# A change to a kernel

A Trainium2 kernel in raw Bass. Each change is traced through the code before it is run; then its result is given, and at the end why.

## The inputs

From the reference program:

~~~python
D_MODEL = 1024
BATCH = 1
SEQ = 1024
DEPTH = 1
DEC_BATCH = 8
DEC_SEQ = 4
PAST_LEN = 4096
PAGE_SIZE = 128
C_CONV = D_MODEL
CONV_WIDTH = 31
N_HEADS = 8
QK_NOPE = 128
QK_ROPE = 64
V_DIM = 128
Q_LORA = 384
KV_LORA = 256
ROPE_THETA = 10000.0
Q_BLOCK = 128
ATTN_SCALE = (QK_NOPE + QK_ROPE) ** -0.5
D_FF = 2816
FFN_CONV_WIDTH = 3
DN_ALPHA = (2.0 * DEPTH) ** 0.25
DN_BETA = (8.0 * DEPTH) ** -0.25
LN_EPS = 1e-5
RMS_EPS = 1e-6
SPLIT_Q = 2 * C_CONV
SPLIT_KV = SPLIT_Q + Q_LORA
SPLIT_KR = SPLIT_KV + KV_LORA
SPLIT_GATE = SPLIT_KR + QK_ROPE
IN_WIDTH = SPLIT_GATE + 2 * D_MODEL
POOL_NUM, POOL_DEN = 5, 4
kernel_name = 'hybrid_conformer_mla_convffn_deepnorm_step'
~~~

The reference program's inputs, by name, type and shape:

~~~text
x_prompt: float32 [1, 1024, 1024]
x_sample: float32 [8, 4, 1024]
cache_kv_latent: float32 [1, 320, 128, 256]
cache_k_rope: float32 [1, 320, 128, 64]
state_conv: float32 [1, 8, 30, 1024]
state_ffn_conv: float32 [1, 8, 2, 5632]
page_table: int32 [8, 32]
w_in: float32 [1, 1024, 4800]
b_in: float32 [1, 4800]
conv_dw_w: float32 [1, 31, 1024]
conv_dw_b: float32 [1, 1024]
conv_ln_g: float32 [1, 1024]
conv_ln_b: float32 [1, 1024]
w_conv_out: float32 [1, 1024, 1024]
q_norm_g: float32 [1, 384]
w_uq: float32 [1, 384, 1536]
kv_norm_g: float32 [1, 256]
w_uk: float32 [1, 256, 8, 128]
w_uv: float32 [1, 256, 8, 128]
w_mla_out: float32 [1, 1024, 1024]
w_mix_out: float32 [1, 1024, 1024]
ln1_g: float32 [1, 1024]
ln1_b: float32 [1, 1024]
w_up: float32 [1, 1024, 5632]
ffn_dw_w: float32 [1, 3, 5632]
ffn_dw_b: float32 [1, 5632]
w_down: float32 [1, 2816, 1024]
ln2_g: float32 [1, 1024]
ln2_b: float32 [1, 1024]
~~~

## The kernel

This version passes the check below. Parts that the changes do not touch are left out, as marked.

~~~python
from contextlib import ExitStack
import numpy as np
import concourse.bass as bass
from concourse import mybir
F32 = mybir.dt.float32
F32R = mybir.dt.float32r
BF16 = mybir.dt.bfloat16
I32 = mybir.dt.int32
ALU = mybir.AluOpType
ACT = mybir.ActivationFunctionType
AX = mybir.AxisListType
P = 128
D = 1024
S = 1024
NB, NT = 8, 4
NS = NB * NT
T = S + NS
CW = 31
FW = 3
H = 8
DN, DR, DV = 128, 64, 128
QL, KL = 384, 256
# ... lines 23 to 25 left out
SCALE = (DN + DR) ** -0.5
# ... lines 27 to 30 left out
C_KR = C_KV + KL
C_G = C_KR + DR
NEG = -1.0e30
MT = D // P
CH = T // 3
# ... lines 36 to 39 left out
V_A, V_GL, V_Q, V_KV, V_KR = 0, 8, 16, 19, 21
V_GA, V_GB, V_CB, V_LG, V_LB, V_QG, V_KG, V_FB = 22, 30, 38, 46, 54, 62, 65, 67
# ... lines 42 to 44 left out
def program(nc, A, O):
    ctx = ExitStack()
    with ctx:
        base0 = (nc.sbuf_base + 63) // 64 * 64
        top = nc.sbuf_usable_end
        def at(name, shape, dt, off):
            size = int(np.prod(shape[1:])) * (2 if dt == BF16 else 4)
            assert base0 + off + size <= top, (name, base0 + off + size, top)
            return nc.alloc_sbuf_tensor_at(name, shape, dt, offset=base0 + off)
        def sem(name):
            return ctx.enter_context(nc.semaphore(name))
        ident = at("ident", [P, P], F32, 0)
# ... lines 57 to 65 left out
        R0 = 4480
# ... lines 67 to 73 left out
        N3 = N2 + 2 * H
# ... lines 75 to 92 left out
        Z = R1 + 4 * XB
# ... lines 94 to 109 left out
        ps6 = ctx.enter_context(nc.psum_tensor("ps6", [P, 6, 512], F32))
        psx = [ps6[:, 0:3, :], ps6[:, 3:6, :]]
        pst = ctx.enter_context(nc.psum_tensor("pst", [P, 2, 512], F32))
        def acc(j):
            return psx[j % 2][:, :, 0:CH]
        def dram(name, shape):
            return nc.dram_tensor(name, shape, F32, kind="Internal").ap()
# ... lines 117 to 127 left out
        X0 = R1
# ... lines 129 to 158 left out
        qsr = at("qsr", [P, H, NS], F32, Z + 26112)
        cnr = at("cnr", [NS, KL], F32, Z + 27136)
        mnew = at("mnew", [H * NT, NB, NS], F32, Z + 28160)
        cnT = at("cnT", [P, 2, NS], F32, Z + 29184)
        krT = at("krT", [P, NS], F32, Z + 29440)
# ... lines 164 to 168 left out
        rinv = at("rinv", [P, 8], F32, Z + 29856)
        HT = H * NT
# ... lines 171 to 179 stand in the diff
        qlr = at("qlr", [P, 2, KL], F32, A0 + 40960)
        selb = at("selb", [P, NB, HT], F32, A0 + 40960)
# ... lines 182 to 188 stand in the diff
        lsg = at("lsg", [P, 2, NB], F32, A0 + 50688)
        ltg = at("ltg", [P, NB], F32, A0 + 50752)
        fac = at("fac", [P, NB], F32, A0 + 50816)
        nmb = at("nmb", [NB, HT], F32, A0 + 50880)
        dfb = at("dfb", [NB, 4, HT], F32, A0 + 51008)
        efb = at("efb", [NB, 4, HT], F32, A0 + 51520)
        tfb = at("tfb", [NB, 4, HT], F32, A0 + 52032)
        lfb = at("lfb", [NB, HT], F32, A0 + 52544)
        rfb = at("rfb", [NB, HT], F32, A0 + 52672)
        ffb = at("ffb", [NB, 4, HT], F32, A0 + 52800)
        qall = at("qall", [P, 3, NB, HT], F32, A0 + 55552)
        pn = at("pn", [NS, HT], F32, Z + 31904)
# ... lines 201 to 206 left out
        wuvp = at("wuvp", [P, 2, H * DV], F32, A0 + 16384)
# ... lines 208 to 306 left out
        free = [sem(f"acc_read_{n}") for n in "ab"]
# ... lines 308 to 335 left out
        qr_t = sem("q_rope_terms")
# ... lines 337 to 351 left out
        wuv_in = sem("w_uv_in")
        c_in_q = [[sem(f"cache{j}_in{g}") for g in range(4)] for j in range(2)]
        k_in = [sem(f"cache_rope_in{g}") for g in range(4)]
        ql_t = sem("w_uk_or_sample_down_parts_in_psum")
        ql_r = sem("w_uk_or_sample_down_parts_read")
        ql_p = sem("q_latent_done")
# ... lines 358 to 365 stand in the diff
        nw_done = sem("new_scores_done")
# ... lines 367 to 373 stand in the diff
        cm_v = sem("combine_steps_vector")
        cm_a = sem("combine_steps_scalar")
# ... lines 376 to 462 left out
        w_in_v = A["w_in"].rearrange("l (k p) c -> p (l k) c", p=P)
        w_co_v = A["w_conv_out"].rearrange("l (k p) c -> p (l k) c", p=P)
        def slot3(t, n):
            return t[:, n % t.shape[1], :].rearrange("p (k c) -> p k c", c=P)
        def split(x):
            return x.rearrange("p (c n) -> p c n", n=CH)
# ... lines 469 to 476 stand in the diff
        CV = count("d p q a b v e f " + " ".join(f"u{k} n{k}" for k in range(MT)))
        CS = count(" ".join(f"sq{m}" for m in range(MT)) + " sd br0 br1 br2 " + " ".join(f"x{k}" for k in range(MT)))
# ... lines 479 to 492 left out
        T_ADD0, T_HI0, T_LO0 = (max(x.values()) for x in (VS, AS, GS))
        RR_IN0, F_IN0 = 16 * MT, [48, 32, 32, 32] + 4 * [8 * MT]
# ... lines 495 to 501 stand in the diff
        BN = {str(t): n for t, n in ((0, 2), (1, 4), (8, 6), (2, 8), (3, 10), (4, 15), (5, 16), (6, 17), (7, 18))}
        PA = count(" ".join(f"c11{t}" for t in range(TH)) + " u23 u20 u43 u21 u40 u22 u41 u42 "
                   + " ".join(f"c12{t}" for t in range(TH)) + " u30 u31 c220 u32 c221 u33 c222 c223 "
                   + " ".join(f"c21{t}" for t in range(TH)))
        p_bank = (pst[:, :, :], ps6[:, 0:2, :], ps6[:, 2:4, :], ps6[:, 4:6, :])
# ... lines 507 to 509 left out
        d_bank = ((ps6[:, 2, :], ps6[:, 3, :], ps6[:, 0, :], ps6[:, 1, :]),
                  (pst[:, 0, :], pst[:, 1, :], ps6[:, 4, :], ps6[:, 5, :]))
        d_tile = lambda e, t: d_bank[e % 2][t]
# ... lines 513 to 523 stand in the diff
        def score_block(i):
            n = (i + 1) * P
# ... lines 526 to 532 left out
        def _(sp):
# ... lines 534 to 536 left out
            for t in range(9):
# ... lines 538 to 543 left out
                if t < 8:
                    sp.dma_start(xrow[t % 4][:, :], A["x_prompt"][0, t * P:(t + 1) * P, :]).then_inc(x_in[t % 4], 16)
                else:
                    sp.dma_start(xrow[0][0:NS, :], A["x_sample"].rearrange("b t c -> (b t) c")).then_inc(x_in[0], 16)
                if t == 0:
                    sp.dma_start(ident[:, :], A["c_ident"]).then_inc(c_in, 16)
            row = lambda v: v.rearrange("l (r p) -> (l r) p", p=P)
            rows = [(0, row(A["b_in"][:, 0:C_KR])), (V_GA, row(A["b_in"][:, C_G:])),
# ... lines 552 to 556 left out
            for c, w, f in kr_parts:
                sp.dma_start(vrow[V_KR:V_KR + 1, c:c + w], A["b_in"][:, C_KR + f:C_KR + f + w]).then_inc(v_in, 16)
# ... lines 559 to 564 left out
            sp.dma_start(maskc[:, :], A["c_mask"]).then_inc(c2_in, 16)
            for t in (2, 3):
                load(t, w_in_v[:, :, gate_cols[t]:gate_cols[t] + P])
            sp.dma_start(wrow[:, :], A["w_mix_out"][0, 0:P, :]).then_inc(wr_in, 16)
# ... lines 569 to 580 left out
            for m in range(1, MT):
# ... lines 582 to 590 left out
                sp.dma_start(wrow[:, :], A["w_mix_out"][0, m * P:(m + 1) * P, :]).then_inc(wr_in, 16)
# ... lines 592 to 765 left out
            def y_store(t):
                n = tile_n(t)
                dst = O["y_p"][0, t * P:(t + 1) * P, :] if t < 8 else O["y_s"].rearrange("b t c -> (b t) c")
# ... lines 769 to 836 left out
        def _(act):
            def hi(n):
                act.wait_ge(raw_in[n % RAW], 16 * (n // RAW + 1))
                act.wait_ge(w_used, n + 1)
                nc.scalar.activation(whi[:, n % HL, :], wraw[:, n % RAW, :], ACT.Copy).then_inc(hi_done, 1)
# ... lines 842 to 876 left out
            for m in range(MT):
                s = m % 2
                past = lambda t: 1 if m >= CSUM and t % 2 == 0 else 0
                for t in range(4):
# ... lines 881 to 901 left out
                    elif t == 1:
                        if m == MT - 2:
                            act.wait_ge(ffn_out, TW_OUT)
                        nc.scalar.activation(split(sg[s][:, :]), acc(1), ACT.Sigmoid,
                                             bias=vec[:, m + V_GL:m + V_GL + 1]).then_inc(free[1], 1)
# ... lines 907 to 953 left out
            def swish(m):
# ... lines 955 to 957 left out
                step(f"x{m}", nc.scalar.activation(tmp[m % 2][:, :], u[:, m, :], ACT.Silu, scale=vec[:, V_LG + m:V_LG + m + 1],
                                                   bias=vec[:, V_LB + m:V_LB + m + 1]))
# ... lines 960 to 1083 left out
            def act_second_rope(h):
                act.wait_ge(proj_done, 2 * h + 1)
                for to, p0, n in ((0, DR, DR), (DR, DR + 32, 32), (DR + 32, DR, 32)):
                    ins = nc.scalar.activation(split(qrb[to:to + n, :]), psx[0][p0:p0 + n, :, 0:CH], ACT.Copy, scale=SCALE)
# ... lines 1088 to 1096 left out
            def act_exp_row(h, i):
# ... lines 1098 to 1100 left out
                nc.scalar.activation(prob_block(i, pbuf[i % 3][:, 0:n]), score_block(i), ACT.Exp, bias=nmx[:, i:i + 1],
                                     accum_out=rs[:, i:i + 1]).then_inc(free[i % 2], 1)
# ... lines 1103 to 1120 left out
            def act_head(h, s, more, i2):
# ... lines 1122 to 1153 left out
                else:
# ... lines 1155 to 1157 left out
                    for r in range(4):
                        act.wait_ge(ql_t, r + 1)
                        nc.scalar.activation(wukT[:, 2 * r:2 * r + 2, :, :].rearrange("p h k n -> p (h k n)"),
                                             psx[r // 2][:, r % 2, :], ACT.Copy).then_inc(ql_r, 1)
                act_out(h, 3)
            act.sem_inc(o_read, 2)
# ... lines 1164 to 1169 left out
            with act.Fori(0, H // 2 - 1) as i:
                for s in range(2):
                    act_head(2 * i + s, s, True, i)
# ... lines 1173 to 1228 stand in the diff
            act.wait_ge(cm_p, 3)
            nc.scalar.activation(olr[:, 0, :], psx[1][:, 0, 0:KL], ACT.Copy).then_inc(cm_a, 1)
            values_hi((MT - 1,), slice(EARLY, S))
            act.wait_ge(cm_p, 4)
            nc.scalar.activation(ol[:, 0, :, :].rearrange("p h (b t) -> p b h t", b=NB),
                                 pst[:, 0, 0:NB * HT].rearrange("p (b h t) -> p b h t", h=H, b=NB), ACT.Copy).then_inc(cm_a, 1)
# ... lines 1235 to 1247 left out
            def said(ins, sem_, name, table):
                told[name] = told.get(name, 0) + 1
                assert len(told) == table[name], name
                ins.then_inc(sem_, 1)
            def step(name, ins):
                said(ins, l1_s, name, AS)
            def square(m):
# ... lines 1255 to 1258 left out
                dst = tmp[m % 2] if m else stat
# ... lines 1260 to 1272 left out
            def biased(c, k, dst):
                return nc.scalar.activation(dst[:, k, part3(c)], res[:, k, part3(c)], ACT.Identity,
                                            bias=vec[:, V_L1B + k:V_L1B + k + 1])
# ... lines 1276 to 1308 left out
            def first_tap(q, v):
                f = q + v * FT
                tap, bias = fwv[:, f:f + 1], vec[:, V_FB + f:V_FB + f + 1]
# ... lines 1312 to 1323 left out
                nc.scalar.activation(hb[v][:, S:].rearrange("p (b t) -> p b t", t=NT), se[v][:, :, 0:NT], ACT.Identity,
                                     bias=bias, scale=tap).then_inc(tap_done, 1)
            def small(q, v):
# ... lines 1327 to 1333 left out
                new = ue[v][:, FW - 1 + S:].rearrange("p (b t) -> p b t", t=NT)
# ... lines 1335 to 1395 left out
            def state_rows_out():
# ... lines 1397 to 1400 left out
                for g, n in ((SG - 2, P), (SG - 1, srows(SG - 1)), (SG, 2 * FT * (FW - 1))):
                    ins = nc.scalar.activation(fout[0:n, g, :], p_rows[0:n, 1, (g - 4) * P:(g - 3) * P], ACT.Copy)
# ... lines 1403 to 1496 left out
        def _(pool):
            pool.sem_inc(lo_done, RAW)
            def lo(n):
                pool.wait_ge(hi_done, n + 1)
                nc.gpsimd.tensor_tensor(wlo[:, n % HL, :], wraw[:, n % RAW, :], whi[:, n % HL, :].bitcast(F32),
                                        ALU.subtract).then_inc(lo_done, 1)
# ... lines 1503 to 1518 left out
            def x_tile(k):
# ... lines 1520 to 1526 left out
                if k:
                    first = tmp[0] if k == 1 else stat
                    nc.gpsimd.tensor_tensor(stat[:, :], first[:, :], tmp[k % 2][:, :], ALU.add).then_inc(x_sum, 1)
# ... lines 1530 to 1585 left out
                                            whi[:, n % HL, 0:w].bitcast(F32), ALU.subtract).then_inc(lo_done, 1 + h % 2)
            kv_rows = A["cache_kv_latent"].rearrange("l g (a r) c -> (l g a) (r c)", r=8)
# ... lines 1588 to 1599 stand in the diff
            pool.wait_ge(idx_done, 4)
            pool.wait_ge(w_used, N2 + HL + 2 * H)
            pool.wait_ge(orow_out[0], 32 * 5)
            pool.wait_ge(orow_out[1], 32 * 4)
            for g in range(4):
                gather_rope(0, g)
# ... lines 1606 to 1609 left out
            gather_latent(0, 3)
            for b in range(1, NB):
# ... lines 1612 to 1626 stand in the diff
                if m == 0:
# ... lines 1628 to 1632 left out
            def low(c):
                for k in (1, 3, 5, 7):
                    if k < 4:
# ... lines 1636 to 1638 left out
                        nc.gpsimd.tensor_scalar(res[:, k, part3(c)], res[:, k, part3(c)], vec[:, V_L1B + k:V_L1B + k + 1],
                                                None, ALU.add).then_inc(l1_g, 1)
# ... lines 1641 to 1698 left out
        def _(dve):
# ... lines 1700 to 1712 left out
            with dve.Fori(0, MT // 2) as i:
                for s in range(2):
# ... lines 1715 to 1735 left out
                    rows = gs_ext[s][:, :, :]
# ... lines 1737 to 1740 left out
                    half = [0, 0]
                    for k_ in range(CW):
                        for x in range(2):
# ... lines 1744 to 1748 left out
                            dst = um[:, x * 512:(x + 1) * 512] if k_ == CW - 1 else pst[:, x, :]
# ... lines 1750 to 1752 left out
                        if k_ == 0:
                            after(k)
                            last = link(nc.vector.reduce_sum(um[:, S:], prod[:, :, :, :].rearrange("p b t k -> p (b t) k"),
                                                             axis=AX.X))
# ... lines 1757 to 1903 left out
            def dve_values(h, r):
                dve.wait_ge(proj_hi, 5 * h + (4 + r))
                rows = slice(2 * r, 2 * r + 2)
# ... lines 1907 to 1955 left out
            dve.sem_inc(pt_lo, 2)
# ... lines 1957 to 1964 left out
            for g in range(4):
                nc.vector.tensor_scalar(idx[:, :, g], ptb[:, :], 16.0, part[:, g:g + 1],
                                        ALU.mult, ALU.add).then_inc(idx_done, 1)
            dve_head(H - 2, 0, True, H // 2 - 1)
            dve_head(H - 1, 1, False, H // 2 - 1)
            dve.wait_ge(pv_done, 4 * H + 1)
# ... lines 1971 to 1979 stand in the diff
            dve.wait_ge(ql_p, 1)
            nc.vector.tensor_copy(qlr[:, 1, :], psx[0][:, 1, 0:KL]).then_inc(ql_c, 1)
# ... lines 1982 to 2047 stand in the diff
            maxes, sums = (pst[0:NB, 0, k * P:(k + 1) * P] for k in range(2))
            nc.vector.tensor_reduce(out=nmb[:, :], in_=maxes.rearrange("b (j q) -> b q j", q=HT), axis=AX.X, op=ALU.min
                                    ).then_inc(cm_v, 1)
            dve.wait_ge(cm_v, 2)
            over_groups = lambda x: x[:, :].unsqueeze(1).to_broadcast([NB, 4, HT])
            nc.vector.tensor_tensor(dfb[:, :, :], over_groups(nmb), maxes.rearrange("b (j q) -> b j q", q=HT), ALU.subtract
                                    ).then_inc(cm_v, 1)
            dve.wait_ge(cm_a, 1)
            nc.vector.tensor_tensor(tfb[:, :, :], efb[:, :, :], sums.rearrange("b (j q) -> b j q", q=HT), ALU.mult
                                    ).then_inc(cm_v, 1)
            dve.wait_ge(cm_v, 4)
            nc.vector.reduce_sum(lfb[:, :], tfb[:, :, :].rearrange("b j q -> b q j"), axis=AX.X).then_inc(cm_v, 1)
# ... lines 2060 to 2077 left out
            nc.vector.tensor_copy(olr[:, 1, :], psx[1][:, 1, 0:KL]).then_inc(cm_v, 1)
            dve.wait_ge(cm_p, 4)
            nc.vector.tensor_copy(ol[:, 1, :, :].rearrange("p h (b t) -> p b h t", b=NB),
                                  pst[:, 1, 0:NB * HT].rearrange("p (b h t) -> p b h t", h=H, b=NB)).then_inc(cm_v, 1)
# ... lines 2082 to 2092 left out
            for m in range(MT):
                dve.wait_ge(w_used, N3 + m + HL + 1)
# ... lines 2095 to 2101 left out
                nc.vector.tensor_tensor(mt[m % 2][:, :], mt[m % 2][:, :], stg[m % 2][:, :], ALU.add).then_inc(mg_done, 1)
# ... lines 2103 to 2107 left out
            def step(name, ins):
                told[name] = 1
                assert len(told) == VS[name], name
                ins.then_inc(l1_v, 1)
# ... lines 2112 to 2245 left out
            def a_sum(x):
# ... lines 2247 to 2249 left out
                if e == 2:
                    dve.wait_ge(dn2_in[k % CR], DN2_IN0[k % CR] + 16 * (k // CR + 1))
                    ins = nc.vector.tensor_tensor(kept, raw, a_raw2(k), ALU.add)
                elif e == 3:
                    dve.wait_ge(ml_done, F_LO0 + x - KH + 1)
                    ins = nc.vector.tensor_tensor(kept, kept, raw, ALU.subtract)
                else:
                    dve.wait_ge(l1_v, SUM0 + x - 3 * KH + 1)
                    ins = nc.vector.tensor_tensor(raw, raw, kept, ALU.subtract)
# ... lines 2259 to 2264 left out
            dve.sem_inc(h_chain, 12)
            dve.sem_inc(f_done, 1)
# ... lines 2267 to 2296 left out
            def step(name, ins):
                said[name] = 1
                assert len(said) == YV[name], name
                ins.then_inc(y_v, 1)
            def add(name, out, a, b):
                added[name] = 1
                assert len(added) == PA[name], name
                nc.vector.tensor_tensor(out, a, b, ALU.add).then_inc(p_add, 1)
# ... lines 2305 to 2325 left out
            def second_row_end(t):
                dve.wait_ge(p_add, PA[f"u3{t}"])
                add(f"c22{t}", acc_c[:, t, :], acc_a[:, t, :], acc_c[:, t, :])
            def second_row(t):
                dve.wait_ge(y_t, 6 * TH + t + 1)
                dve.wait_ge(p_add, PA[f"c22{t}"])
                add(f"c21{t}", acc_a[:, t, :], d_tile(6, t), acc_a[:, t, :])
            def y_part(t, h):
                return halves_of(t)[h] if t < 8 else d_tile(4, h)[0:NS, :]
            def y_out_of(t, h):
                return halves_of(t)[h] if t < 8 else yrow[0:NS, h * NH:(h + 1) * NH]
# ... lines 2337 to 2343 stand in the diff
                    dve.wait_ge(p_add, PA[f"c2{h + 1}{t - TH}"])
                return nc.vector.bn_stats(bst[t][0:n, h, :], y_part(t, h))
# ... lines 2346 to 2351 left out
            def normalise(t):
# ... lines 2353 to 2358 left out
                for h in (1, 0):
                    ins = nc.vector.scalar_tensor_tensor(out=y_out_of(t, h), in0=y_part(t, h), scalar=mv[t][0:n, 0:1],
# ... lines 2361 to 2369 left out
            for x in range(2, NX):
# ... lines 2371 to 2379 left out
                if x == 20:
                    nc.vector.reduce_sum(spick[:, :], ident[:, :].rearrange("p (r q) -> p q r", q=NS), axis=AX.X).then_inc(ql_c, 1)
# ... lines 2382 to 2407 left out
        def _(pe):
# ... lines 2409 to 2725 left out
            pe.sem_inc(t_done, 3)
            pe.sem_inc(pv_done, 1)
# ... lines 2728 to 2740 left out
            pe.wait_ge(ql_r, 4)
# ... lines 2742 to 2744 left out
            for half in range(2):
                for x in range(4):
                    h = 4 * half + x
                    last = nc.tensor.matmul(psx[0][x * NS:(x + 1) * NS, half, 0:KL], qsn[:, h, :],
                                            wukT[:, h, :, :].rearrange("p k n -> p (k n)"), start=True, stop=True)
            last.then_inc(ql_p, 1)
            pe.wait_ge(ql_r, 5)
            pe.wait_ge(ql_c, 3)
            for half in range(2):
# ... lines 2754 to 2865 stand in the diff
                    for w in (whi, wlo):
                        nc.tensor.matmul(psx[0][:, c, 0:CH], slot3(w, N3)[:, k, :], vth[:, k, part3(c)],
                                         start=k == 0 and w is whi, stop=False)
            def mla_lo(cs_, ks):
                for k in ks:
                    pe.wait_ge(vl_done, max(MT // 2 + 1 if 2 in cs_ else 0, k + (1 if k < MT // 2 else 2)))
                    for c in cs_:
                        last = nc.tensor.matmul(psx[0][:, c, 0:CH], slot3(whi, N3)[:, k, :], vtl[:, k, part3(c)],
                                                start=False, stop=k == KT - 1)
                return last
            pe.wait_ge(lo_done, N3 + RAW + 1)
            mla_hi(0, range(KT))
            prob_turn(NB - 1, psx[1])
# ... lines 2879 to 2885 stand in the diff
            pe.wait_ge(cm_v, 9)
            pe.wait_ge(or_done, NB)
            for half in range(2):
                for x in range(4):
                    b = 4 * half + x
                    last = nc.tensor.matmul(psx[1][x * HT:(x + 1) * HT, half, 0:KL], selb[:, b, :], orw[:, b, :],
# ... lines 2892 to 2901 left out
            pe.wait_ge(wuv_in, 16)
# ... lines 2903 to 2925 left out
            def step(name, ins):
                told[name] = 1
                assert len(told) == PS[name], name
                ins.then_inc(l1_p, 1)
# ... lines 2930 to 3157 left out
    new = np.full((NS, NB, H, NT), NEG, np.float32)
# ... lines 3159 to 3165 left out
def kernel(**inputs):
# ... lines 3167 to 3169 left out
    arrays, ins, outs = {}, {}, {}
# ... lines 3171 to 3175 left out
        ins[name] = nc.dram_tensor(f"in_{name}", a.shape, mybir.dt.from_np(a.dtype), kind="ExternalInput").ap()
    for name, shape in _OUTS:
        outs[name] = nc.dram_tensor(f"out_{name}", shape, F32, kind="ExternalOutput").ap()
# ... lines 3179 to 3181 left out
~~~

## The check

Each version is built for the chip and then run in the instruction-level simulator with its race detector on. The run must end, and the outputs must be finite and agree with the reference within bounds. A version can fail by a data race, a semaphore race, a deadlock, NaN or inf, wrong values, a read of memory that it has not written, or a refusal by the build. The simulator fills memory that was never written with NaN and refuses most reads of bytes that still belong to an earlier tile.

## Change 1, to the kernel above

~~~diff
--- before.py
+++ after.py
@@ -171,9 +171,11 @@
         NTL = PAST // P
         cb = [at(f"cb{j}", [P, NTL, KL], F32, X0 + j * 32768) for j in range(2)]
         A0 = U0 + XB
-        ctb = [at(f"ct{g}", [P, 2, 512], F32, (R0 + 8192 + g * 4096, R0 + 16384 + g * 4096, A0 - 16384 + g * 4096)[g // 2 if g < 4 else 2])
-               for g in range(8)]
-        kt = [at(f"kt{p}", [P, 2, 2, P], F32, A0 + 16384 + p * 2048) for p in range(4)]
+        QD, LB, RB = 32, KL // 32, DR // 32
+        ctb = [at(f"ct{g}", [P, LB, NTL // 4, QD], F32, (R0 + 8192, R0 + 24576, A0, A0 + 8192)[g]) for g in range(4)]
+        ctr = at("ctr", [P, RB, NTL, QD], F32, A0 + 16384)
+        qrl = [at(f"qrl{x}", [P, NB, LB // 2, HT], F32, (R0 + 20480, R0 + 36864)[x]) for x in range(2)]
+        qrr = at("qrr", [P, NB, RB, HT], F32, X0 + 65536)
         kb = at("kb", [P, NTL, DR], F32, A0 + 32768)
         orw = at("orw", [P, NB, KL], F32, A0 + 24576)
         px = at("px", [P, 8, P], F32, A0 + 40960)
@@ -182,7 +184,6 @@
         olr = at("olr", [P, 2, KL], F32, A0 + 41984)
         vsr = at("vsr", [P, 2, DV], F32, A0 + 40960)
         ex = at("ex", [P, 2 * 512 + NS], F32, A0 + 45056)
-        qc = [at(f"qc{j}", [P, 4, HT], F32, A0 + 49408 + j * 512) for j in range(2)]
         sn = at("sn", [P, NS], F32, A0 + 50432)
         mxc = at("mxc", [P, 2], F32, A0 + 50560)
         nmg = at("nmg", [P, NB], F32, A0 + 50624)
@@ -358,8 +359,6 @@
         ql_c = sem("q_latent_read")
         qc_done = sem("sample_queries_set")
         ct_done = sem("cache_transposed")
-        ct_a = sem("cache_copied_by_scalar")
-        ct_v = sem("cache_copied_by_vector")
         sc_done = sem("sample_scores_done")
         mf_done = sem("sample_max_done")
         ex_done = sem("sample_exp_done")
@@ -367,7 +366,6 @@
         nw_read = sem("new_scores_read")
         spt_done = sem("sample_prob_transposed")
         spt_a = sem("sample_prob_copied_by_scalar")
-        spt_v = sem("sample_prob_copied_by_vector")
         spv_done = sem("sample_pv_steps")
         or_done = sem("sample_out_copied")
         cm_p = sem("combine_steps_tensor")
@@ -469,8 +467,6 @@
         gate_cols = (0, D, C_G + D, C_G)
         PVB = (0, 1, 1, 0)
         kr_parts = ((0, 64, 0), (64, 32, 32), (96, 32, 0))
-        def place(j, u):
-            return psx[(j + u) % 2]
         def count(names):
             return {name: k + 1 for k, name in enumerate(names.split())}
         STEPS = 5 + 2 * CW + 3
@@ -495,7 +491,7 @@
         S3_0, SUM0, RS0, RD0 = T_ADD0 + 8, T_ADD0 + 8 + KH, T_HI0 + 8, T_LO0 + 4
         RS = {n: RS0 + j + 1 for j, n in enumerate(("11", "22", "samples", "12", "21"))}
         TW_IN, TW_C, TW_OUT = 32 * KH, 4 * KH, 16 * KH
-        UP_V0, UP_A0, F_HI0, F_LO0, SP_T0, SP_C0 = MT, MT, 2 * MT + 1, MT, 4, 6
+        UP_V0, UP_A0, F_HI0, F_LO0, SP_T0, SP_C0 = MT, MT, 2 * MT + 1, MT, 4, 11
         part3 = lambda c: slice(c * CH, (c + 1) * CH)
         Y_TURN = (0, 1, 8, 2, 3, 4, 5, 6, 7)
         YV = count(" ".join(f"s{t} a{t} r{t} b{t}0 b{t}1" for t in Y_TURN))
@@ -513,11 +509,16 @@
         d_parts = lambda e: d_bank[(e + 1) % 2][TH - 1]
         halves_of = lambda t: ((acc_b[:, t, :], acc_d[:, t, :]) if t < TH else
                                (acc_a[:, t - TH, :], acc_c[:, t - TH, :]))
-        TURN = [g + (g >= 4) for g in range(8)]
-        A_CHUNK, A_PAIR, A_ALL = (1, 3, 4, 5, 6, 8, 9, 11), {0: 2, 2: 7, 3: 10}, 11
-        V_CHUNK, V_PAIR, V_ALL = (1, 2, 3, 5, 6, 7, 8, 9), {1: 4}, 9
+        S4 = ps6[:, 1:5, 0:NTL // 4 * QD]
+        Q_SETS = 7
         W = psx[1][:, 2, :]
         EARLY = 2 * CH
+        def set_in_psum(x):
+            return (ps6[:, 2 + x // 2, x % 2 * 256:(x % 2 + 1) * 256] if x < LB else ps6[:, 0, (x - LB) * 256:(x - LB + 1) * 256]
+                    ).rearrange("p (h b t) -> p b h t", h=H, b=NB)
+        def query_set(x):
+            return (qrl[x // (LB // 2)][:, :, x % (LB // 2), :] if x < LB else qrr[:, :, x - LB, :]
+                    ).rearrange("p b (h t) -> p b h t", h=H)
         def key_parts(i):
             n = (i + 1) * P
             return [(0, n)] if n <= 512 else [(0, n // 2), (n // 2, n)] if i == 4 else [(0, 512), (512, n)]
@@ -1173,56 +1174,47 @@
             act_head(H - 2, 0, True, H // 2 - 1)
             act_head(H - 1, 1, False, H // 2 - 1)
             act.wait_ge(pv_done, 4 * H + 1)
-            def chunk_a(b, j, g):
-                act.wait_ge(ct_done, 8 * b + (g + 1))
-                nc.scalar.activation(ctb[g][:, 0, :], place(j, TURN[g])[:, 0, :], ACT.Copy).then_inc(ct_a, 1)
-                if g // 2 in A_PAIR and g % 2 == 0:
-                    nc.scalar.activation(kt[g // 2][:, :, :, :].rearrange("p c w n -> p (c w n)"), psx[0][:, 2, :], ACT.Copy
-                                         ).then_inc(ct_a, 1)
             def act_exp(b):
                 act.wait_ge(mf_done, 3 * b + 3)
+                if b:
+                    act.wait_ge(spt_done, b)
+                by_slot = lambda x: x.rearrange("p (t i k) -> p i t k", i=4, k=QD)
+                nc.scalar.activation(by_slot(ex[:, 0:1024]), S4.rearrange("p i (t k) -> p i t k", k=QD), ACT.Exp,
+                                     bias=nmg[:, b:b + 1], accum_out=lsg[:, 0, b:b + 1])
+                nc.scalar.activation(ex[:, 1024:], sn[:, :], ACT.Exp, bias=nmg[:, b:b + 1],
+                                     accum_out=lsg[:, 1, b:b + 1]).then_inc(ex_done, 1)
+            def prob_copies(b, turned):
                 act.wait_ge(spt_done, b + 1)
-                nc.scalar.activation(ex[:, 0:1024], pst[:, :, :].rearrange("p r n -> p (r n)"), ACT.Exp,
-                                     bias=nmg[:, bass.ds(b, 1)],
-                                     accum_out=lsg[:, 0, bass.ds(b, 1)])
-                nc.scalar.activation(ex[:, 1024:], sn[:, :], ACT.Exp, bias=nmg[:, bass.ds(b, 1)],
-                                     accum_out=lsg[:, 1, bass.ds(b, 1)]).then_inc(ex_done, 1)
-            def prob_a(b, turned):
-                act.wait_ge(spt_done, b + 2)
-                nc.scalar.activation(px[:, 0:4, :].rearrange("p t q -> p (t q)"), turned[:, 0, :], ACT.Copy
-                                     ).then_inc(spt_a, 1)
+                if b:
+                    act.wait_ge(spv_done, b)
+                for x in range(2):
+                    ins = nc.scalar.activation(px[:, 4 * x:4 * x + 4, :].rearrange("p t q -> p (t q)"), turned[:, x, :], ACT.Copy)
+                    if x == 0:
+                        ins.then_inc(spt_a, 1)
+                nc.scalar.activation(pn[:, :], W[0:NS, 288:288 + HT], ACT.Copy).then_inc(spt_a, 1)
             def values_hi(ks, cols):
                 for k in ks:
                     nc.scalar.activation(vth[:, k, cols], vt[:, k, cols], ACT.Copy).then_inc(vh_done, 1)
-            def act_sample(b, j, first=False, last=False):
-                chunk_a(b, j, 0)
-                chunk_a(b, j, 1)
-                if not first:
-                    act_exp(b - 1)
-                chunk_a(b, j, 2)
-                chunk_a(b, j, 3)
-                if not first:
-                    prob_a(b - 1, place(j, 4))
-                for g in range(4, 8):
-                    chunk_a(b, j, g)
-                    if last and g in (4, 7):
-                        act.wait_ge(spv_done, 2 * (NB - 1))
-                        values_hi(range(g - 4, g) if g == 4 else range(4, MT), slice(0, EARLY))
             act.wait_ge(ql_p, 1)
             nc.scalar.activation(qlr[:, 0, :], psx[0][:, 0, 0:KL], ACT.Copy).then_inc(ql_r, 1)
             act.wait_ge(ql_p, 2)
             nc.scalar.activation(qall[:, 1, :, :].rearrange("p b (h t) -> p b h t", h=H),
                                  pst[:, 1, 0:H * NS].rearrange("p (h b t) -> p b h t", h=H, b=NB), ACT.Copy).then_inc(ql_r, 1)
-            act_sample(0, 0, True)
-            hi(N3)
-            hi(N3 + 1)
-            with act.Fori(0, NB // 2 - 1) as i:
-                act_sample(2 * i + 1, 1)
-                act_sample(2 * i + 2, 0)
-            act_sample(NB - 1, 1, last=True)
-            act_exp(NB - 1)
-            act.dma_start(wuvp[:, :, :], A["w_uv"][0].rearrange("(k p) h n -> p k (h n)", p=P)).then_inc(wuv_in, 16)
-            prob_a(NB - 1, psx[1])
+            act.wait_ge(ql_p, 3)
+            for x in range(LB // 2):
+                nc.scalar.activation(query_set(x), set_in_psum(x), ACT.Copy).then_inc(ql_r, 1)
+            nc.scalar.activation(query_set(LB), set_in_psum(LB), ACT.Copy).then_inc(ql_r, 1)
+            for b in range(NB):
+                act_exp(b)
+                if b == NB - 1:
+                    act.dma_start(wuvp[:, :, :], A["w_uv"][0].rearrange("(k p) h n -> p k (h n)", p=P)).then_inc(wuv_in, 16)
+                    hi(N3 + 1)
+                prob_copies(b, pst if b < NB - 1 else psx[1])
+                if b == 0:
+                    hi(N3)
+                if b == NB - 2:
+                    act.wait_ge(spv_done, NB - 1)
+                    values_hi(range(MT), slice(0, EARLY))
             act.wait_ge(cm_v, 3)
             nc.scalar.activation(efb[:, :, :], dfb[:, :, :], ACT.Exp).then_inc(cm_a, 1)
             values_hi(range(MT - 1), slice(EARLY, S))
@@ -1588,12 +1580,12 @@
             kr_rows = A["cache_k_rope"].rearrange("l g (a r) c -> (l g a) (r c)", r=8)
             def gather_rope(b, g):
                 if b:
-                    pool.wait_ge(ct_done, 8 * (b - 1) + 2 * g + 1)
+                    pool.wait_ge(ct_done, 5 * (b - 1) + 1)
                 pool.indirect_dma_start(kb[:, 8 * g:8 * g + 8, :].rearrange("p t c -> p (t c)"), None, kr_rows,
                                         bass.IndirectOffsetOnAxis(ap=idx[:, b, g:g + 1], axis=0)).then_inc(k_in[g], 16)
             def gather_latent(b, g):
                 if b >= 2:
-                    pool.wait_ge(spv_done, 2 * (b - 2) + 1 + g // 2)
+                    pool.wait_ge(spv_done, b - 1)
                 pool.indirect_dma_start(cb[b % 2][:, 8 * g:8 * g + 8, :].rearrange("p t c -> p (t c)"), None, kv_rows,
                                         bass.IndirectOffsetOnAxis(ap=idx[:, b, g:g + 1], axis=0)
                                         ).then_inc(c_in_q[b % 2][g], 16)
@@ -1612,15 +1604,14 @@
                 if b == 1:
                     for g in range(4):
                         gather_latent(b, g)
-                for g in range(3):
+                for g in range(4):
                     gather_rope(b, g)
                 if b > 1:
                     for g in range(4):
                         gather_latent(b, g)
-                gather_rope(b, 3)
                 if b == 2:
                     lo(N3)
-                    lo(N3 + 1)
+            lo(N3 + 1)
             for n in range(N3 + 2, N5 + 2):
                 lo(n)
                 m = n - N4 - 1
@@ -1971,9 +1962,6 @@
             hbt = lambda x: x.rearrange("p (h b t) -> p b h t", h=H, b=NB)
             nc.vector.tensor_copy(qall[:, 2, :, :].rearrange("p b (h t) -> p b h t", h=H),
                                   hbt(qsr[:, :, :].rearrange("p h n -> p (h n)"))).then_inc(ql_c, 1)
-            for j in range(2):
-                nc.vector.memset(qc[j][DR:P, 2, :], 0.0).then_inc(qc_done, 1)
-                nc.vector.memset(qc[j][0:DR, 3, :], 0.0).then_inc(qc_done, 1)
             nc.vector.memset(krT[DR:P, :], 0.0).then_inc(qc_done, 1)
             nc.vector.memset(sn[:, :], NEG).then_inc(qc_done, 1)
             nc.vector.reduce_sum(sel[:, :], ident[:, :].rearrange("p (r q) -> p q r", q=HT), axis=AX.X).then_inc(ql_c, 1)
@@ -1982,66 +1970,44 @@
             dve.wait_ge(ql_p, 2)
             nc.vector.tensor_copy(qall[:, 0, :, :].rearrange("p b (h t) -> p b h t", h=H),
                                   hbt(pst[:, 0, 0:H * NS])).then_inc(ql_c, 1)
-            def queries(b, j):
-                at_b = lambda x: x.rearrange("p o n -> p (o n)")
-                nc.vector.tensor_copy(qc[j][:, 0:2, :], qall[:, 0:2, bass.ds(b, 1), :].rearrange("p k o n -> p k (o n)")
-                                      ).then_inc(qc_done, 1)
-                nc.vector.tensor_copy(qc[j][0:DR, 2, :], at_b(qall[0:DR, 2, bass.ds(b, 1), :])).then_inc(qc_done, 1)
-                nc.vector.tensor_copy(qc[j][DR:P, 3, :], at_b(qall[DR:P, 2, bass.ds(b, 1), :])).then_inc(qc_done, 1)
-            def chunk_v(b, j, g):
-                dve.wait_ge(ct_done, 8 * b + (g + 1))
-                nc.vector.tensor_copy(ctb[g][:, 1, :], place(j, TURN[g])[:, 1, :]).then_inc(ct_v, 1)
-                if g // 2 in V_PAIR and g % 2 == 0:
-                    nc.vector.tensor_copy(kt[g // 2][:, :, :, :].rearrange("p c w n -> p (c w n)"), psx[0][:, 2, :]
-                                          ).then_inc(ct_v, 1)
-            def new_scores(b, first):
+            def turn_rope(b):
+                if b:
+                    dve.wait_ge(sc_done, b)
+                for g in range(4):
+                    dve.wait_ge(k_in[g], 16 * (b + 1))
+                nc.vector.transpose(ctr[:, :, :, :], kb[:, :, :].rearrange("p t (j k) -> p j t k", k=QD)).then_inc(ct_done, 1)
+            def turn_latent(b, g):
+                dve.wait_ge(c_in_q[b % 2][g], 16 * (b // 2 + 1))
+                nc.vector.transpose(ctb[g][:, :, :, :], cb[b % 2][:, 8 * g:8 * g + 8, :].rearrange("p t (j k) -> p j t k", k=QD)
+                                    ).then_inc(ct_done, 1)
+            def new_scores(b):
                 dve.wait_ge(nw_done, b + 1)
-                if not first:
+                if b:
                     dve.wait_ge(ex_done, b)
-                nc.vector.tensor_tensor(sn[0:HT, :], W[0:HT, 256:256 + NS],
-                                        mnew[:, bass.ds(b, 1), :].rearrange("p o n -> p (o n)"), ALU.add).then_inc(nw_read, 1)
+                nc.vector.tensor_tensor(sn[0:HT, :], W[0:HT, 256:256 + NS], mnew[:, b, :], ALU.add).then_inc(nw_read, 1)
                 dve.wait_ge(nw_read, b + 1)
                 nc.vector.reduce_max(mxc[:, 1:2], sn[:, :], axis=AX.X).then_inc(mf_done, 1)
             def group_max(b):
-                dve.wait_ge(sc_done, 2 * b + 2)
-                nc.vector.reduce_max(mxc[:, 0:1], pst[:, :, :].rearrange("p r n -> p (r n)"), axis=AX.X).then_inc(mf_done, 1)
+                dve.wait_ge(sc_done, b + 1)
+                nc.vector.reduce_max(mxc[:, 0:1], S4, axis=AX.XY).then_inc(mf_done, 1)
                 dve.wait_ge(mf_done, 3 * b + 2)
-                nc.vector.reduce_max(nmg[:, bass.ds(b, 1)], mxc[:, :], axis=AX.X, negate=True).then_inc(mf_done, 1)
-            def prob_v(b, turned):
-                dve.wait_ge(spt_done, b + 2)
-                nc.vector.tensor_copy(px[:, 4:8, :].rearrange("p t q -> p (t q)"), turned[:, 1, :])
-                nc.vector.tensor_copy(pn[:, :], W[0:NS, 288:288 + HT]).then_inc(spt_v, 1)
+                nc.vector.reduce_max(nmg[:, b:b + 1], mxc[:, :], axis=AX.X, negate=True).then_inc(mf_done, 1)
             def out_copy(b):
-                dve.wait_ge(spv_done, 2 * b + 2)
-                nc.vector.tensor_copy(orw[:, bass.ds(b, 1), :].rearrange("p o n -> p (o n)"), W[:, 0:KL]).then_inc(or_done, 1)
-            def dve_sample(b, j, first=False, last=False):
-                chunk_v(b, j, 0)
-                if not first:
-                    group_max(b - 1)
-                for g in range(1, 4):
-                    chunk_v(b, j, g)
-                if not first:
-                    prob_v(b - 1, place(j, 4))
-                chunk_v(b, j, 4)
-                if not first:
+                dve.wait_ge(spv_done, b + 1)
+                nc.vector.tensor_copy(orw[:, b, :], W[:, 0:KL]).then_inc(or_done, 1)
+            dve.wait_ge(ql_p, 3)
+            for x in range(LB // 2, LB):
+                nc.vector.tensor_copy(query_set(x), set_in_psum(x)).then_inc(qc_done, 1)
+            nc.vector.tensor_copy(query_set(LB + 1), set_in_psum(LB + 1)).then_inc(qc_done, 1)
+            for b in range(NB):
+                turn_rope(b)
+                for g in range(3):
+                    turn_latent(b, g)
+                new_scores(b)
+                if b:
                     out_copy(b - 1)
-                chunk_v(b, j, 5)
-                chunk_v(b, j, 6)
-                new_scores(b, first)
-                chunk_v(b, j, 7)
-                if not last:
-                    queries(b + 1, 1 - j)
-            dve.wait_ge(ql_c, 4)
-            dve.wait_ge(ql_r, 6)
-            dve.wait_ge(qc_done, 6)
-            queries(0, 0)
-            dve_sample(0, 0, first=True)
-            with dve.Fori(0, NB // 2 - 1) as i:
-                dve_sample(2 * i + 1, 1)
-                dve_sample(2 * i + 2, 0)
-            dve_sample(NB - 1, 1, last=True)
-            group_max(NB - 1)
-            prob_v(NB - 1, psx[1])
+                turn_latent(b, 3)
+                group_max(b)
             dve.wait_ge(ex_done, NB)
             nc.vector.tensor_tensor(ltg[:, :], lsg[:, 0, :], lsg[:, 1, :], ALU.add).then_inc(cm_v, 1)
             dve.wait_ge(cm_p, 1)
@@ -2337,7 +2303,7 @@
             def half_stats(t, h):
                 n = tile_n(t)
                 if t == 8:
-                    dve.wait_ge(ql_p, 2 + h + 1)
+                    dve.wait_ge(ql_p, 3 + h + 1)
                 elif t < TH:
                     dve.wait_ge(p_add, PA[f"c1{h + 1}{t}"])
                 else:
@@ -2754,112 +2720,69 @@
                 for k in range(2):
                     last = nc.tensor.transpose(pst[:, k, half * P:(half + 1) * P], qlr[:, half, k * P:(k + 1) * P], ident[:, :])
             last.then_inc(ql_p, 1)
+            for x in range(LB):
+                for half in range(2):
+                    nc.tensor.matmul(ps6[:, 2 + x // 2, x % 2 * 256 + half * P:x % 2 * 256 + (half + 1) * P],
+                                     qlr[:, half, x * QD:(x + 1) * QD].unsqueeze(1).to_broadcast([P, 4, QD]), ident[:, :],
+                                     start=True, stop=True)
+            pe.wait_ge(qr_t, 3 * H)
+            for x in range(RB):
+                last = nc.tensor.matmul(ps6[:, 0, x * 256:(x + 1) * 256],
+                                        ident[:, x * QD:(x + 1) * QD].unsqueeze(1).to_broadcast([P, 4, QD]),
+                                        qsr[:, :, :].rearrange("p h n -> p (h n)"), start=True, stop=True)
+            last.then_inc(ql_p, 1)
             pe.wait_ge(ql_c, 4)
-            pe.wait_ge(ql_r, 6)
-            def head(b, j, first):
-                if not first:
-                    pe.wait_ge(or_done, b)
+            pe.wait_ge(ql_r, 11)
+            pe.wait_ge(qc_done, Q_SETS)
+            def head(b):
+                if b:
+                    pe.wait_ge(nw_read, b)
                 dst = W[0:HT, 256:256 + NS]
                 for k in range(2):
-                    nc.tensor.matmul(dst, qc[j][:, k, :], cnT[:, k, :], start=k == 0, stop=False)
-                nc.tensor.matmul(dst, qc[j][:, 2, :], krT[:, :], start=False, stop=True).then_inc(nw_done, 1)
-            def turn(b, j, g, first, half):
-                if g % 2 == 0:
-                    pe.wait_ge(c_in_q[j][g // 2], 16 * half + 16)
-                    pe.wait_ge(k_in[g // 2], 16 * b + 16)
-                if g == 5:
-                    if not first:
-                        pe.wait_ge(spt_a, b)
-                        pe.wait_ge(spt_v, b)
-                elif g >= 2:
-                    before = {2: 0, 3: 1, 4: 3, 6: 4, 7: 5}[g]
-                    pe.wait_ge(ct_a, A_ALL * b + A_CHUNK[before])
-                    pe.wait_ge(ct_v, V_ALL * b + V_CHUNK[before])
-                elif not first:
-                    pe.wait_ge(ct_a, A_ALL * b + (A_CHUNK[6 + g] - A_ALL))
-                    pe.wait_ge(ct_v, V_ALL * b + (V_CHUNK[6 + g] - V_ALL))
-                dst = place(j, TURN[g])
-                for v in range(4):
-                    for k in range(2):
-                        last = nc.tensor.transpose(dst[:, k, v * P:(v + 1) * P], cb[j][:, 4 * g + v, k * P:(k + 1) * P],
-                                                   ident[:, :])
-                if g % 2 == 0:
-                    pair = g // 2
-                    if pair == 2:
-                        pe.wait_ge(ct_v, V_ALL * b + V_PAIR[1])
-                    elif pair:
-                        pe.wait_ge(ct_a, A_ALL * b + A_PAIR[pair - 1])
-                    elif not first:
-                        pe.wait_ge(ct_a, A_ALL * b + (A_PAIR[3] - A_ALL))
-                    for v in range(4):
-                        t = 8 * pair + 2 * v
-                        last = nc.tensor.transpose(psx[0][:, 2, v * P:(v + 1) * P],
-                                                   kb[:, t:t + 2, :].rearrange("p t c -> p (t c)"), ident[:, :])
-                last.then_inc(ct_done, 1)
-            def scores(b, j, r, first=False):
-                if r == 0:
-                    pe.wait_ge(ct_a, A_ALL * b + A_CHUNK[3])
-                    pe.wait_ge(ct_v, V_ALL * b + V_CHUNK[3])
-                    pe.wait_ge(qc_done, 3 * b + 9)
-                    if not first:
-                        pe.wait_ge(ex_done, b)
-                else:
-                    pe.wait_ge(ct_a, A_ALL * b + A_ALL)
-                    pe.wait_ge(ct_v, V_ALL * b + V_ALL)
-                for step in range(4):
-                    for x in range(4):
-                        g = 4 * r + x
-                        out = pst[x * HT:(x + 1) * HT, r, :]
-                        if step < 2:
-                            nc.tensor.matmul(out, qc[j][:, step, :], ctb[g][:, step, :], start=step == 0, stop=False)
-                        else:
-                            out = out.rearrange("q (w e n) -> q e w n", w=2, e=2)[:, step - 2, :, :]
-                            last = nc.tensor.matmul(out, qc[j][:, step, :], kt[g // 2][:, g % 2, :, :], start=False,
-                                                    stop=step == 3)
+                    nc.tensor.matmul(dst, qall[:, k, b, :], cnT[:, k, :], start=k == 0, stop=False)
+                nc.tensor.matmul(dst, qall[:, 2, b, :], krT[:, :], start=False, stop=True).then_inc(nw_done, 1)
+            def scores(b):
+                for step, x in enumerate((*range(LB, LB + RB), *range(LB))):
+                    if step == 0:
+                        pe.wait_ge(ct_done, 5 * b + 1)
+                    if step == RB:
+                        pe.wait_ge(ct_done, 5 * b + 5)
+                    for g in range(4):
+                        for i in range(4):
+                            rows = slice(i * QD, (i + 1) * QD)
+                            if x < LB:
+                                w, keys = qrl[x // (LB // 2)][rows, b, x % (LB // 2), :], ctb[g][rows, x, :, :]
+                            else:
+                                w, keys = qrr[rows, b, x - LB, :], ctr[rows, x - LB, 8 * g:8 * g + 8, :]
+                            last = nc.tensor.matmul(S4[g * HT:(g + 1) * HT, i, :], w, keys.rearrange("p t k -> p (t k)"),
+                                                    start=step == 0, stop=step == LB + RB - 1)
                 last.then_inc(sc_done, 1)
             def prob_turn(b, turned):
                 pe.wait_ge(ex_done, b + 1)
+                if b:
+                    pe.wait_ge(spt_a, 2 * b)
                 for t in range(8):
                     nc.tensor.transpose(turned[:, t // 4, (t % 4) * P:(t % 4 + 1) * P], ex[:, t * P:(t + 1) * P],
                                         ident[:, :])
                 nc.tensor.transpose(W[0:NS, 288:288 + P], ex[:, 1024:], ident[:, :]).then_inc(spt_done, 1)
-            def values(b, j):
-                pe.wait_ge(spt_a, b + 1)
-                pe.wait_ge(spt_v, b + 1)
+            def values(b):
+                pe.wait_ge(spt_a, 2 * b + 1)
+                if b:
+                    pe.wait_ge(or_done, b)
                 for t in range(8):
-                    for x in range(4):
-                        last = nc.tensor.matmul(W[x * HT:(x + 1) * HT, 0:KL], px[:, t, x * HT:(x + 1) * HT],
-                                                cb[j][:, 16 * (t // 4) + 4 * x + t % 4, :], start=t == 0,
-                                                stop=t == 7 and x > 0)
-                    if t == 3:
-                        last.then_inc(spv_done, 1)
+                    if t == 4:
+                        pe.wait_ge(spt_a, 2 * b + 2)
+                    for g in range(4):
+                        nc.tensor.matmul(W[g * HT:(g + 1) * HT, 0:KL], px[:, t, g * HT:(g + 1) * HT], cb[b % 2][:, 8 * g + t, :],
+                                         start=t == 0, stop=t == 7 and g > 0)
                 nc.tensor.matmul(W[0:HT, 0:KL], pn[:, :], cnr[:, :], start=False, stop=True).then_inc(spv_done, 1)
-            def pe_sample(b, j, half, first=False):
-                turn(b, j, 0, first, half)
-                if not first:
-                    scores(b - 1, 1 - j, 1)
-                turn(b, j, 1, first, half)
-                turn(b, j, 2, first, half)
-                turn(b, j, 3, first, half)
-                if not first:
-                    pe.wait_ge(ct_a, A_ALL * b + A_CHUNK[2])
-                    pe.wait_ge(ct_v, V_ALL * b + V_CHUNK[2])
-                    prob_turn(b - 1, place(j, 4))
-                turn(b, j, 4, first, half)
-                if not first:
-                    values(b - 1, 1 - j)
-                scores(b, j, 0, first)
-                turn(b, j, 5, first, half)
-                turn(b, j, 6, first, half)
-                head(b, j, first)
-                turn(b, j, 7, first, half)
-            pe.sem_inc(spt_done, 1)
-            pe_sample(0, 0, 0, first=True)
-            for i in range(0, NB // 2 - 1):
-                pe_sample(2 * i + 1, 1, i)
-                pe_sample(2 * i + 2, 0, i + 1)
-            pe_sample(NB - 1, 1, NB // 2 - 1)
-            scores(NB - 1, 1, 1)
+            for b in range(NB):
+                if b:
+                    prob_turn(b - 1, pst)
+                head(b)
+                if b:
+                    values(b - 1)
+                scores(b)
             def mla_hi(c, ks):
                 for k in ks:
                     pe.wait_ge(vh_done, 2 * MT + 1 if c == 2 else k + 1)
@@ -2879,7 +2802,7 @@
             pe.wait_ge(cm_v, 1)
             nc.tensor.transpose(pst[0:NB, 0, 0:P], nmg[:, :], ident[:, :])
             nc.tensor.transpose(pst[0:NB, 0, P:2 * P], ltg[:, :], ident[:, :]).then_inc(cm_p, 1)
-            values(NB - 1, 1)
+            values(NB - 1)
             pe.wait_ge(cm_v, 7)
             nc.tensor.transpose(pst[:, 1, 0:NB], ffb[:, :, :].rearrange("b j q -> b (j q)"), ident[0:NB, 0:NB]).then_inc(cm_p, 1)
             mla_hi(1, range(0, 3))
~~~

### Trace

1. The diff, in order.
 - Buffers: `ctb` becomes four tiles, `kt` and `qc` go, and `ctr`, `qrl`, `qrr` arrive.
 - Semaphores `ct_a`, `ct_v`, `spt_v` and the helper `place` go. `SP_C0` changes from 6 to 11. `S4` (ps6 banks 1 to 4), `Q_SETS` and the query-set views are added; `W` stays ps6 bank 5.
 - Scalar: exp reads `S4`, `prob_copies` now also writes `pn` from `W`, and query sets are copied from PSUM.
 - Pool: gather waits are recounted and `lo(N3 + 1)` moves later.
 - Vector: 32x32 transposes replace PSUM copies, and the queries step goes.
 - `half_stats` waits for one more `ql_p`.
 - Tensor: replicated query sets are built, and scores use 32-row tiles. The loop is `prob_turn(b-1)`, `head(b)`, `values(b-1)`, `scores(b)`.

2. Space. One `ctb` is 8·8·32·4 = 8192 bytes, at R0+8192, R0+24576, A0 and A0+8192, the old `ctb` ranges. `ctr` is 2·32·32·4 = 8192 bytes at A0+16384, the old `kt` range. Each `qrl` is 4096 bytes. `qrr` is 2048 bytes just after the two 32768-byte `cb`. The weight-slot declarations are left out. The delays of `hi(N3 + 1)` and `lo(N3 + 1)` past `act_exp(7)` fit the two `qrl` addresses. `wuvp` covers `ctr`, but its DMA follows `act_exp(7)`, which needs `mf_done` 24, which follows `sc_done` 8. That reuse is closed.

3. Counts. `qc_done` gets two memsets, four sets and one rope set, making 7 = `Q_SETS`. `ql_r` gets 4 + 1 + 1 + 4 + 1 = 11, which matches both `SP_C0` and the PE wait. `ct_done` gets five per sample, so `5 * b + 1` is rope and `5 * b + 5` the last latent. `spt_a` gets two per sample. Whether `qr_t` reaches `3 * H` is decided in left-out lines.

4. Do the scores address the right keys? A block transpose puts cb[32i+p', t, 32j+k] at row 32i+k, column (j, t, p'). The weight set repeats dimension 32x+k on all four row groups, so `S4[g*32+q, i, t*32+p']` is key partition 32i+p' of tile 8g+t. `by_slot` writes it to ex column t·128+i·32+p', and `values` multiplies `px[:, t, g...]` by `cb[..., 8 * g + t, :]`. The mapping agrees. Row tile i writes bank 1+i, so different row tiles never share a bank, the hazard which the Trainium skill's PSUM page describes.

5. Buffer reuse and progress. At b=0 no slot wait is needed. At b=3, `turn_rope(3)` waits `sc_done` 3, so `ctr` and `ctb` are free. `gather_latent(3, g)` waits `spv_done` 2, so values(1) is done with `cb[1]`. At b=7, `prob_turn(6)` waits `ex_done` 7, then head(7), values(6), scores(7). `act_exp(7)` needs group_max(7), which needs scores(7). The scalar wait for `spv_done` 7 at b=6 needs values(6), which needs `prob_copies(6)`, issued earlier, and no later scalar step. No cycle appears.

6. Memset `sn` on Vector has lost its `dve.wait_ge(qc_done, 6)`. Is it ordered before `new_scores(0)`? That step waits `nw_done` 1, and PE issued head(0) after `pe.wait_ge(qc_done, Q_SETS)`, so the chain closes it.

7. Query sets in PSUM. Sets 0 to 3 are in banks 2 and 3, read by Scalar; sets 4 to 7 are in banks 4 and 5, read by Vector. Rope sets 8 and 9 are both in bank 0, at columns 0:256 and 256:512. Scalar runs `query_set(LB)` and Vector `query_set(LB + 1)`. Does anything order these two? Each engine waits only `ql_p` 3, then makes four copies, then its bank-0 copy; neither waits on the other. By the Trainium skill's PSUM page, a Scalar read and a Vector read of one bank and quadrant collide even at disjoint columns. This pair is unordered.

8. `W`, bank 5. The PE loop at b=1 is `prob_turn(0, pst)`, whose last transpose writes `W[0:NS, 288:288 + P]` and raises `spt_done` to 1, then `head(1)`. `head(1)` waits `nw_read` 1, satisfied long before, and writes `W[0:HT, 256:256 + NS]`. Scalar, after `spt_done` 1, makes two `px` copies and then reads `W[0:NS, 288:288 + HT]` into `pn`, raising `spt_a` to 2. Does `head(1)` wait for that? It does not: the `spt_a` 2 wait stands in `values(0)`, after head. So PE may write partitions 0 to 31 of bank 5 while Scalar reads the same quadrant. The columns differ, 256:288 against 288:320, but the bank is one. The removed order had `values(b - 1)` with its `spt_v` wait before `head(b)`, and `pn` was copied by Vector.

9. `new_scores(1)` on Vector waits `nw_done` 2 and then reads `W[0:HT, 256:256 + NS]`. PE goes from `head(1)` to `values(0)`, which waits `spt_a` 1 and writes `W[..., 0:KL]` on all quadrants, with no `nw_read` 2 wait. Vector's read of bank 5 and PE's write to it are thus unordered, and Vector's read is also unordered with Scalar's `pn` read. The same holds at b=4 and b=7.

10. Does the other side of `W` close? `out_copy(b - 1)` precedes `group_max(b)` on Vector, which gates `act_exp(b)`, `ex_done` and hence `prob_turn(b)`. That one is ordered. `px` reuse waits `spv_done` b, and `pst` reuse waits `spt_a` 2b. `S4` reuse goes through `ex_done`.

11. Weighing. Addresses, counts and arithmetic agree where printed. What remains is bank sharing: two engines reading bank 0 in the query sets, met first, then PE writing bank 5 while Scalar or Vector reads it, in each sample from b=1. No semaphore orders them, so a detector that works by bank should report a conflict on any schedule. If it works by bytes alone, the columns are disjoint and the version could run through. The forecast is a data race in the form of a PSUM bank conflict.

Verdict before the run: it fails with a data race (chance of passing: 27 in 100).

### Result

The version was refused by the build.

~~~text
AssertionError: matmul: the stationary operand (lhsT) lowers to [[512, 128], [0, 4], [1, 32]], which must be a [K, M] pattern with exactly one free dimension (got 3 dims including the partition dim); slice or rearrange lhsT so its free dims merge (the compiler back end: "RHS AP can only have one free dimension")
  line 3102, in kernel: program(nc, ins, outs)
  line 2373, in program: @block.tensor
  line 2725, in _: nc.tensor.matmul(ps6[:, 2 + x // 2, x % 2 * 256 + half * P:x % 2 * 256 + (half + 1) * P],
~~~

## Trying a fix

The build stops at the first query-set matmul. Its stationary operand is `qlr[:, half, x * QD:(x + 1) * QD].unsqueeze(1).to_broadcast([P, 4, QD])`. Row step 512 is `2 * KL`, and 128 is the partitions. The broadcast leaves `[0, 4]` before `[1, 32]`; steps 0 and 1 cannot merge into one free dimension, which a stationary operand must have. Change 1 introduced this line. The rope loop repeats the slip with the broadcast slice of `ident`. The repair must still put one copy of each 32-row set on all four groups of 32 partitions. Four matmuls, each with the plain 32-column slice and output partitions `i * QD:(i + 1) * QD`, do so. Storing a replicated operand first would need new space and another wait. The other printed stationary operands of the change have one free dimension.

~~~diff
--- before.py
+++ after.py
@@ -2723,12 +2723,13 @@
             for x in range(LB):
                 for half in range(2):
-                    nc.tensor.matmul(ps6[:, 2 + x // 2, x % 2 * 256 + half * P:x % 2 * 256 + (half + 1) * P],
-                                     qlr[:, half, x * QD:(x + 1) * QD].unsqueeze(1).to_broadcast([P, 4, QD]), ident[:, :],
-                                     start=True, stop=True)
+                    for i in range(4):
+                        nc.tensor.matmul(ps6[i * QD:(i + 1) * QD, 2 + x // 2, x % 2 * 256 + half * P:x % 2 * 256 + (half + 1) * P],
+                                         qlr[:, half, x * QD:(x + 1) * QD], ident[:, :], start=True, stop=True)
             pe.wait_ge(qr_t, 3 * H)
             for x in range(RB):
-                last = nc.tensor.matmul(ps6[:, 0, x * 256:(x + 1) * 256],
-                                        ident[:, x * QD:(x + 1) * QD].unsqueeze(1).to_broadcast([P, 4, QD]),
-                                        qsr[:, :, :].rearrange("p h n -> p (h n)"), start=True, stop=True)
+                for i in range(4):
+                    last = nc.tensor.matmul(ps6[i * QD:(i + 1) * QD, 0, x * 256:(x + 1) * 256],
+                                            ident[:, x * QD:(x + 1) * QD],
+                                            qsr[:, :, :].rearrange("p h n -> p (h n)"), start=True, stop=True)
             last.then_inc(ql_p, 1)
             pe.wait_ge(ql_c, 4)
~~~

Each stationary slice now has one free dimension, and the four outputs fill the same 128 partitions. All groups are single matmuls with full contraction, so clearing written-bits loses no partial sum. The last rope matmul alone still raises `ql_p`, so no count or space total moves. The build stopped before anything ran, so the unordered accesses to bank 0 and to `W` found in steps 7 to 9 remain open and may show as a race; left-out buffer ranges are a smaller risk. Chance of passing: 52 in 100.

The patched version failed with a data race.

~~~text
PsumBankConflict: PSUM bank conflict (core 0): Activation READ(ps6) and the earlier DVE READ(ps6) both use PSUM bank 0, partitions 0-31, and nothing orders them: the earlier instruction is DVE instruction #979 and engine Activation is only synchronized with DVE instructions through #973. Two engines may not access one 2048-byte PSUM bank within the same 32-partition quadrant at the same time, reads included and whether or not their bytes overlap (here partitions 0-127 on DVE and 0-127 on Activation): the bank is one single-ported RAM per partition and the hardware does not arbitrate. On trn2 the NEFF runs to completion and NRT reports TRAINIUM_NC_ERROR_TYPE_PSUM_COLLISION (NRT_EXEC_COMPLETED_WITH_ERR, code 1004), a colliding read can return corrupted data and a colliding Activation or DVE write is mostly dropped; measured for every pairing of a PE write, an Activation read or write and a DVE read or write in one block, clean across quadrants and across banks. Order the two with a semaphore wait, or put them on different banks. (neuron-cc's scheduler fences such pairs, in a pass conco
~~~

### A second try, on top of the first

The first try's fault is gone; one that it hid shows, the pair of step 7. By the message, Activation's read of `ps6` bank 0 knows DVE only through #973, while DVE's earlier read is #979; its text is cut. These are likely `query_set(LB)` and `query_set(LB + 1)`, both released by `ql_p` 3. Waiting for `qc_done` 7 puts the scalar read last. The same slip stands in bank 5. `head(b)` must wait for `spt_a` 2b before writing beside the `pn` read; through `nw_done` this also orders `new_scores(b)`. `values(b - 1)` must wait for `nw_read` b+1. The last `values(7)`, which has no head before it, writes after `spt_a` 15 while `pn` raises 16, so the wait for 2b+2 moves to its start.

~~~diff
--- before.py
+++ after.py
@@ -1204,4 +1204,5 @@
             for x in range(LB // 2):
                 nc.scalar.activation(query_set(x), set_in_psum(x), ACT.Copy).then_inc(ql_r, 1)
+            act.wait_ge(qc_done, Q_SETS)
             nc.scalar.activation(query_set(LB), set_in_psum(LB), ACT.Copy).then_inc(ql_r, 1)
             for b in range(NB):
@@ -2739,4 +2740,5 @@
                 if b:
                     pe.wait_ge(nw_read, b)
+                    pe.wait_ge(spt_a, 2 * b)
                 dst = W[0:HT, 256:256 + NS]
                 for k in range(2):
@@ -2768,10 +2770,8 @@
                 nc.tensor.transpose(W[0:NS, 288:288 + P], ex[:, 1024:], ident[:, :]).then_inc(spt_done, 1)
             def values(b):
-                pe.wait_ge(spt_a, 2 * b + 1)
+                pe.wait_ge(spt_a, 2 * b + 2)
                 if b:
                     pe.wait_ge(or_done, b)
                 for t in range(8):
-                    if t == 4:
-                        pe.wait_ge(spt_a, 2 * b + 2)
                     for g in range(4):
                         nc.tensor.matmul(W[g * HT:(g + 1) * HT, 0:KL], px[:, t, g * HT:(g + 1) * HT], cb[b % 2][:, 8 * g + t, :],
@@ -2783,4 +2783,5 @@
                 head(b)
                 if b:
+                    pe.wait_ge(nw_read, b + 1)
                     values(b - 1)
                 scores(b)
~~~

Every printed pair on banks 0 and 5 is now ordered, and no increment is added. The new risk is a cycle. `spt_a` 2b needs `prob_turn(b - 1)` and `values(b - 2)`, both issued before `head(b)`. `nw_read` b+1 needs `head(b)` and gathers that wait only for `values(b - 2)`; `qc_done` 7 needs no scalar step after `ql_p` 3. No cycle appears. Space ranges and waits in left-out lines remain the doubt, since the first run stopped early. Chance of passing: 72 in 100.

The patched version passed the check.

The run confirms the four-way split and a PSUM order the detector accepts; the patched version was not run on a chip. It cures the faults, but the waits of the second try were not tested singly. `values` gives up overlap with the second `px` copy and the `pn` copy. The last forecast's "gathers that wait only for `values(b - 2)`" is false: `gather_rope` waits for `ct_done` 5(b-1)+1. Its progress argument still holds.

## Why change 1 failed

A plain matmul's stationary operand (no DoubleRow `perf_mode`) must lower to exactly one free dimension beside the partitions; the build's message states the one-dimension rule. The old code fed plain slices such as `qc[j][:, k, :]`. The build refuses the version, so no program exists.

The second rule, on the Trainium skill's PSUM page, is that two engines need an order on one bank and quadrant. Before, the printed Scalar and Vector copies of one chunk took different banks. The bank `psx[0][:, 2, :]`, which both engines read in turn, was handed over by PE through its waits on `ct_a` and `ct_v` and its increment of `ct_done`. `values(b - 1)`, with its `spt_v` wait, preceded `head(b)`.

The trace in hindsight. Step 4 took the replicated layout as given: "The weight set repeats dimension 32x+k on all four row groups". It did not ask whether the matmul producing it is a legal instruction, and no step wrote out the lhsT pattern of the two `to_broadcast([P, 4, QD])` operands.

Step 11's "What remains is bank sharing" was false: the shape of the two operands remained too, and a refusal at build precedes any race. Once the build passed, the detector worked by bank and reported a conflict on bank 0, in line with step 7. The findings of steps 8 and 9 on bank 5 rest on the printed waits; no run reported them separately. The patched version orders all three and passes. The counts in step 3 (7 and 11) hold and stay unchanged in it.

To carry over. When a change feeds a broadcast or other multi-dimensional view to a matmul as lhsT, write out its [step, count] list and check that the free dimensions merge into one, before studying races. Then mend the races too: a refusal by the build hides them.
